# A change to a kernel

A Trainium2 kernel in Tile for eight cores. Each change is traced through the code before it is run; then its result is given, and at the end why.

## The inputs

From the reference program:

~~~python
D_MODEL = 1024
BATCH = 1
SEQ = 512
DEPTH = 1
D_FF = 2816
MLSTM_HEADS = 4
MLSTM_DQK = 128
MLSTM_DV = 256
MLSTM_CHUNK = 64
CONV_WIDTH = 4
FOX_HEADS = 16
FOX_DH = 64
FOX_BLOCK = 128
N_MOD = 9
EPS = 1e-6
MLSTM_QK = MLSTM_HEADS * MLSTM_DQK
MLSTM_V = MLSTM_HEADS * MLSTM_DV
FOX_W = FOX_HEADS * FOX_DH
MIX_SPLITS = (MLSTM_QK, MLSTM_QK, MLSTM_V, MLSTM_V, MLSTM_HEADS, MLSTM_HEADS, FOX_W, FOX_W, FOX_W, FOX_HEADS, D_MODEL, D_MODEL)
MIX_WIDTH = 2 * MLSTM_QK + 2 * MLSTM_V + 2 * MLSTM_HEADS + 3 * FOX_W + FOX_HEADS + 2 * D_MODEL
kernel_name = "hybrid_mlstm_fox_macaron_adaln"
_drawn_inputs = setup_float32
def setup_float32(seed: int = 0) -> dict:
    key = jax.random.key(0)
    ks = jax.random.split(key, 24)
    f32 = jnp.float32
    L = DEPTH
    D = D_MODEL
    def nrm(k, shape, scale):
        return jax.random.normal(k, shape, f32) * scale
    def gain(k, shape):
        return 1.0 + 0.05 * jax.random.normal(k, shape, f32)
    offs = _mix_offsets()
    b_mix = nrm(ks[9], (L, MIX_WIDTH), 0.02)
    b_mix = b_mix.at[:, offs[5]:offs[6]].add(jnp.linspace(3.0, 6.0, MLSTM_HEADS))
    b_mix = b_mix.at[:, offs[9]:offs[10]].add(jnp.linspace(2.0, 7.0, FOX_HEADS))
    return {
        "x": nrm(ks[0], (BATCH, SEQ, D), 1.0),
        "c": nrm(ks[1], (BATCH, D), 1.0),
        "w_ada": nrm(ks[2], (L, D, N_MOD * D), 0.5 * D ** -0.5),
        "b_ada": nrm(ks[3], (L, N_MOD * D), 0.02),
        "ffn1_norm_g": gain(ks[4], (L, D)),
        "ffn1_w_in": nrm(ks[5], (L, D, 2 * D_FF), D ** -0.5),
        "ffn1_w_out": nrm(ks[6], (L, D_FF, D), D_FF ** -0.5),
        "mix_norm_g": gain(ks[7], (L, D)),
        "w_mix": nrm(ks[8], (L, D, MIX_WIDTH), D ** -0.5),
        "b_mix": b_mix,
        "conv_w": nrm(ks[10], (L, CONV_WIDTH, 2 * MLSTM_QK), CONV_WIDTH ** -0.5),
        "conv_b": nrm(ks[11], (L, 2 * MLSTM_QK), 0.02),
        "mlstm_norm_g": gain(ks[12], (L, MLSTM_HEADS, MLSTM_DV)),
        "fox_q_norm_g": gain(ks[13], (L, FOX_HEADS, FOX_DH)),
        "fox_k_norm_g": gain(ks[14], (L, FOX_HEADS, FOX_DH)),
        "w_branch_a": nrm(ks[15], (L, MLSTM_V, D), MLSTM_V ** -0.5),
        "w_branch_b": nrm(ks[16], (L, FOX_W, D), FOX_W ** -0.5),
        "w_out": nrm(ks[17], (L, D, D), D ** -0.5),
        "ffn2_norm_g": gain(ks[18], (L, D)),
        "ffn2_w_in": nrm(ks[19], (L, D, 2 * D_FF), D ** -0.5),
        "ffn2_w_out": nrm(ks[20], (L, D_FF, D), D_FF ** -0.5),
    }
def setup_float32(seed=0):
    import zlib
    import numpy as np
    out = dict(_drawn_inputs(seed))
    spreads = {}
    factors = {'b_ada': 3.69,
     'ffn1_norm_g': 7.629,
     'mix_norm_g': 8.0,
     'conv_b': 64.0,
     'mlstm_norm_g': 44.7,
     'fox_q_norm_g': 8.0,
     'fox_k_norm_g': 8.0,
     'ffn2_norm_g': 7.689,
     'conv_w': 3.448}
    for name, (base, spread) in spreads.items():
        noise = np.random.default_rng([zlib.crc32(name.encode()), seed]).standard_normal(out[name].shape)
        drawn = base * np.exp(spread * noise) if base else spread * noise
        out[name] = __import__('jax').numpy.asarray(drawn.astype(out[name].dtype))
    for name, factor in factors.items():
        out[name] = (out[name] * factor).astype(out[name].dtype)
    return out
def setup_inputs():
    return {k: jnp.asarray(v).astype(jnp.bfloat16) for k, v in setup_float32(0).items()}
~~~

## The kernel

This version passes the check below. Parts that the changes do not touch are left out, as marked.

~~~python
import math
import concourse.bass as bass
from concourse import mybir
from concourse.masks import make_identity
BF = mybir.dt.bfloat16
HF = mybir.dt.float16
F32 = mybir.dt.float32
U32 = mybir.dt.uint32
I32 = mybir.dt.int32
AF = mybir.ActivationFunctionType
OP = mybir.AluOpType
AX = mybir.AxisListType
GROUPS = [list(range(8))]
CORES = ("core_a", "core_b", "hbm")
EPS = 1e-6
NEG = -1e30
BULK = 4
HT = 256
CH = ((0, 128), (128, 128), (256, 96))
def input_shard_spec():
    return {
        "ffn1_w_out": (None, CORES, None),
        "ffn2_w_out": (None, None, CORES),
        "w_out": (None, None, CORES),
    }
def kernel(tc, ins, outs):
    nc = tc.nc
    out = outs[0]
    pe, ve, sc, gp, sp = nc.tensor, nc.vector, nc.scalar, nc.gpsimd, nc.sync
    with (
# ... lines 31 to 34 left out
        tc.tile_pool(name="dram", bufs=1, space=bass.MemoryType.DRAM) as dp,
# ... lines 36 to 39 left out
    ):
        PE_ONLY = {mybir.EngineType.PE}
        DVE_ACT = {mybir.EngineType.DVE, mybir.EngineType.Activation}
        def small(shape, dt, name):
            t = pq.tile([128, 160], F32, name=name, tag="sm")
            if dt != F32:
                t = t[:].bitcast(dt)
            n = 1
            for i in shape[1:]:
                n *= i
            t = t[0:shape[0], 0:n]
            return t if len(shape) == 2 else t.rearrange("p (a b) -> p a b", a=shape[1])
        def mmt(name="mm"):
            return pm.tile([128, 512], F32, name=name, tag="mm")
        def exchange(dst, src, stream, a2a=False, pat=None):
            with tc.collective(replica_groups=GROUPS, shared_outs=[dst], sems=1, stream=stream) as cc:
                pat = {"rearrange": "R p S f -> S p R f"} if a2a else pat or {"repeat": "R p f -> S p R f"}
                inc = cc.remote_dma_broadcast_einops(dst, src, remote_sem=cc.sems[0], **pat)
                cc.wait_inc(cc.sems[0], inc, acquire=[dst])
        SYNC = mybir.DependencyInfo(mybir.DependencyClass.Sync, mybir.DependencyReason.DATA)
        big = []
        def bulk(dst, src, after=None):
            ins_ = sp.dma_start(out=dst, in_=src)
            if len(big) >= BULK:
                tc.add_manual_dep(ins_.ins, big[-BULK].ins.name, SYNC, reason="bulk loads in flight")
            if after is not None:
                tc.add_manual_dep(ins_.ins, after.ins.name, SYNC, reason="late loads")
            big.append(ins_)
            return ins_
        ones = kp.tile([128, 256], BF, name="ones")
        ve.memset(ones[:], 1.0)
        pid = sp.partition_id()
        onez = kp.tile([128, 16], F32, name="onez")
        ve.memset(onez[:], 0.0)
        ve.memset(onez[:, 8:9], 1.0)
        oneh = kp.tile([128, 8], F32, name="oneh")
        vc = kp.tile([8, 128], BF, name="vc")
        v1 = kp.tile([128, 128], BF, name="v1")
        v2 = kp.tile([128, 128], BF, name="v2")
        xt = [kp.tile([128, 1024], BF, name=f"xt{t}") for t in range(4)]
# ... lines 80 to 82 left out
        ident = kp.tile([128, 128], BF, name="ident")
# ... lines 84 to 89 left out
        def load_ada(name, first, per, after=None):
            t = wp.tile([128, 8, per * 128], BF, name=name, tag=name if per == 2 else "wa")
            src = wada[:, :, bass.ds(pid * (per * 128) + first * 128, per * 128)]
            for k in range(0, 8, 4):
                bulk(t[:, k:k + 4, :], src[:, k:k + 4, :], after)
            return t
        def load_w_in(n, between=()):
            t = wp.tile([128, 8, 2, 352], BF, name="wi_" + n)
            src = ins[n][0].rearrange("(k p) c -> p k c", p=128)
            for j in range(2):
                for x_ in between if j else ():
                    bulk(*x_)
                for k in range(0, 8, 4):
                    bulk(t[:, k:k + 4, j, :], src[:, k:k + 4, bass.ds(pid * 352 + 2816 * j, 352)])
            return t
        def load_w_out(n):
            t = wp.tile([128, 3, 1024], BF, name="wo_" + n)
            for ci, (c0, m) in enumerate(CH):
                bulk(t[:m, ci, :], ins[n][0, c0:c0 + m, :])
            return t
# ... lines 110 to 112 left out
        xo = kp.tile([128, 4, 128], BF, name="xo")
# ... lines 114 to 118 left out
        wT = wp.tile([128, 8, 4, 128], BF, name="wT")
        wK = wp.tile([128, 8, 768], BF, name="wK")
        graw = wp.tile([128, 9, 4], BF, name="graw")
        bK = wp.tile([128, 768], BF, name="bK")
        ve.memset(bK[:], 0.0)
        cbw = kp.tile([128, 2, 128], BF, name="cbw")
# ... lines 125 to 152 left out
        gm = kp.tile([128, 128], BF, name="gm")
        sp.dma_start(out=gm[:], in_=ins["mlstm_norm_g"].rearrange("a h d -> a (h d)")[0:1, bass.ds(pid * 128, 128)]
                     .broadcast_to([128, 128]))
        def warm(n):
            ps = mmt("warm")
            for _ in range(n):
                pe.matmul(ps[:, 0:256], lhsT=ones[:, 0:128], rhs=ones[:], start=True, stop=True)
# ... lines 160 to 164 left out
        identh = kp.tile([128, 128], HF, name="identh")
        ve.tensor_copy(out=identh[:], in_=ident[:])
        negh = kp.tile([128, 128], HF, name="negh")
        ve.memset(negh[:], -1.0)
        posh = kp.tile([128, 128], HF, name="posh")
        ve.memset(posh[:], 1.0)
        zerof = kp.tile([128, 256], F32, name="zerof")
        ve.memset(zerof[:], 0.0)
        def rsqrt(v, shape, name):
            p, n = shape
            y = tp.tile([128, n], F32, name="y_" + name, tag=f"rsy{n}")
            t = tp.tile([128, n], F32, name="t_" + name, tag=f"rst{n}")
            w = tp.tile([128, n], F32, name="w_" + name, tag=f"rsw{n}")
# ... lines 178 to 186 left out
        RS = 0.375
        mhalf = kp.tile([128, 2], F32, name="mhalf")
        ve.memset(mhalf[:], -0.5)
        def pool_rsqrt(v, name):
            y = tp.tile([128, 2], F32, name="r_" + name, tag="prs")
            gp.tensor_tensor(out=y[:], in0=v, in1=mhalf[:], op=OP.pow)
            return y
        pst = small([128, 8], BF, "pstc")
        pe.transpose(pst[:], vc[:], ident[0:8, 0:8])
        cth = kp.tile([128, 8], F32, name="cth")
        sc.activation(out=cth[:], in_=pst[:], func=AF.Tanh, scale=0.5)
        csil = kp.tile([128, 8], BF, name="csil")
        chalf = kp.tile([128, 8], F32, name="chalf")
        ve.tensor_scalar(out=chalf[:], in0=pst[:], scalar1=0.5, scalar2=None, op0=OP.mult)
        ve.scalar_tensor_tensor(out=csil[:], in0=cth[:], scalar=1.0, in1=chalf[:], op0=OP.add, op1=OP.mult)
        mod = kp.tile([128, 72], F32, name="mod")
        def ada_mine(w, per, name, eng):
# ... lines 204 to 208 left out
            mine = kp.tile([128, per], F32, name="mine_" + name)
            if eng is sc:
                sc.activation(out=mine[:], in_=ps[:, 0:per], func=AF.Copy)
            else:
                ve.tensor_copy(out=mine[:], in_=ps[:, 0:per])
            every = kp.tile([128, 8, per], F32, name="every_" + name)
            exchange(every[:], mine[:], "ada")
            return every
        def ada_mod(every, first, per):
            ve.tensor_tensor(out=mod[:, first:first + 8 * per], in0=every[:].rearrange("p a b -> p (a b)"),
                             in1=v1t[:, first:first + 8 * per], op=OP.add)
        def scale_of(first, row, name):
            t = kp.tile([128, 8], F32, name=name)
            ve.scalar_tensor_tensor(out=t[:], in0=mod[:, first:first + 8], scalar=1.0, in1=v1t[:, row:row + 8],
                                    op0=OP.add, op1=OP.mult)
            return t
        def own(cols, mul, name):
            t = kp.tile([128, 1], F32, name=name)
            junk = tp.tile([128, 8], F32, name="ownj", tag="ownj")
            ve.tensor_tensor_reduce(out=junk[:], in0=cols, in1=oneh[:], scale=mul, scalar=0.0, op0=OP.mult, op1=OP.add,
                                    accum_out=t[:])
            return t
        def gate_of(first, mul, name):
            return own(mod[:, first:first + 8], mul, name)
        u1h = [kp.tile([128, 8, HT], HF, name=f"u1{h}", tag=f"u13{h}") for h in range(2)]
        def x_stat(h):
            ss = tp.tile([128, 2], F32, name="ss", tag="ss")
# ... lines 236 to 238 left out
            ve.tensor_tensor_reduce(out=sq, in0=xt[2 * h + 1][:], in1=xt[2 * h + 1][:], scale=1.0, scalar=0.0,
                                    op0=OP.mult, op1=OP.add, accum_out=ss[:, 1:2])
            ve.tensor_scalar(out=ss[:], in0=ss[:], scalar1=1.0 / 1024, scalar2=EPS, op0=OP.mult, op1=OP.add)
            rs = rsqrt(ss[:], [128, 2], f"x{h}")
            dgs = []
            for j in range(2):
                dg = tp.tile([128, 128], HF, name="dg", tag=f"dg{j}")
                ve.tensor_scalar(out=dg[:], in0=identh[:], scalar1=rs[:, j:j + 1], scalar2=RS, op0=OP.mult, op1=OP.mult)
                dgs.append(dg)
            return dgs
        def x_norm(h, dgs):
            for k2 in range(4):
                ps = (pc.tile([128, 512], F32, name="xT", tag="sc") if k2 % 2 else
                      pv.tile([128, 512], F32, name="xT", tag="av"))
# ... lines 253 to 257 left out
                for i in range(2):
                    k = 2 * k2 + i
                    dst, src = u1h[h][:, k, :], ps[:, i * HT:(i + 1) * HT]
                    if k2 % 2:
                        sc.activation(out=dst, in_=src, func=AF.Identity, scale=A1[:, k:k + 1], bias=mod[:, k:k + 1])
                    else:
                        ve.tensor_scalar(out=dst, in0=src, scalar1=A1[:, k:k + 1], scalar2=mod[:, k:k + 1],
                                         op0=OP.mult, op1=OP.add)
        dgA = x_stat(0)
        ev1 = ada_mine(wa1, 2, "a1", sc)
        pst = small([128, 128], BF, "pst")
        pe.transpose(pst[:, 0:96], v1[0:96, :], ident[0:96, 0:96])
        v1t = kp.tile([128, 96], F32, name="v1t")
        ve.tensor_copy(out=v1t[:], in_=pst[:, 0:96])
        ada_mod(ev1, 0, 2)
        A1 = scale_of(8, 72, "A1")
        x_norm(0, dgA)
        warm(6)
        def ffn_up(rhs, wi, name, hooks={}, send=None):
            hid_t = tp.tile([128, 3, HT], HF, name="hid_" + name, tag="hid")
            pss, ths, got = [mmt() for _ in CH], [], []
            def cols(w, ci):
                if send is not None and ci < 2:
                    return w[:, 0:256].rearrange("p (c i) -> p i c", i=2)[:, ci, :]
                return w[:, CH[ci][0]:CH[ci][0] + CH[ci][1]]
            for j in range(2):
                for ci, (c0, n) in enumerate(CH):
                    if (j, ci) in hooks:
                        hooks[j, ci]()
                    ps = pss[ci]
                    for k in range(8):
                        pe.matmul(ps[:n, j * HT:(j + 1) * HT], lhsT=cols(wi[:, k, j, :], ci), rhs=rhs(k),
                                  start=(k == 0), stop=(k == 7))
                    if j == 0:
                        th = t1.tile([128, HT], F32, name="th", tag=f"th{ci}")
                        ths.append(th)
                        sc.activation(out=th[:n], in_=ps[:n, 0:HT], func=AF.Tanh, scale=0.5)
                        ve.scalar_tensor_tensor(out=th[:n], in0=th[:n], scalar=1.0, in1=ps[:n, 0:HT], op0=OP.add,
                                                op1=OP.mult)
                    else:
                        ve.scalar_tensor_tensor(out=hid_t[:n, ci, :], in0=ths[ci][:n], scalar=1.0 / 16,
                                                in1=ps[:n, HT:2 * HT], op0=OP.mult, op1=OP.mult)
                        if send is not None:
                            t = (tp.tile([128, 8, HT], HF, name="hg", tag="rcv") if ci == 2 else
                                 kp.tile([128, 8, HT], HF, name=f"hg{ci}", tag=f"ya{send}{ci}"))
                            got.append(t)
                            exchange(t[:n], hid_t[:n, ci, :], f"{'hfg'[ci]}{send}")
            return hid_t if send is None else got
        def ffn_down(h, hid_t, wo, name, hooks={}, dve=(2,)):
            send = tp.tile([128, 8, HT], BF, name="snd_" + name, tag="snd")
            for c2 in range(4):
                if c2 in hooks:
                    hooks[c2]()
                ps = mmt()
                for j in range(2):
                    c = 2 * c2 + j
# ... lines 314 to 316 left out
                src = ps[:].rearrange("p (j i) -> p j i", j=2)
                dst = send[:, 2 * c2:2 * c2 + 2, :]
                if c2 in dve:
                    ve.tensor_copy(out=dst, in_=src)
                else:
                    sc.activation(out=dst, in_=src, func=AF.Copy)
            recv = tp.tile([128, 8, HT], BF, name="rcv_" + name, tag="rcv")
            exchange(recv[:], send[:], f"h{h}", a2a=True, pat={"rearrange": "R p S i -> S p R i"})
            return recv
        def summed(recv, name):
            ps = pv.tile([128, HT], F32, name="sum_" + name, tag="av")
            for r in range(8):
                pe.matmul(ps[:], lhsT=ident[:], rhs=recv[:, r, :], start=(r == 0), stop=(r == 7))
            return ps
        def down_tile(name):
            return pv.tile([128, HT], F32, name="down_" + name, tag="av")
        def down_chunk(ps, got, wo, ci):
            n = CH[ci][1]
            for r in range(8):
                pe.matmul(ps[:], lhsT=wo[:n, r, ci, :], rhs=got[ci][:n, r, :], start=(ci == 0 and r == 0),
                          stop=(ci == 2 and r == 7))
        def residual(h, ps, gate, out):
            ve.scalar_tensor_tensor(out=out, in0=ps[:, 0:HT], scalar=gate[:, 0:1], in1=resv[h], op0=OP.mult, op1=OP.add)
        nrm = [{}, {}]
        def norm_send(h, A, name):
            xs = tp.tile([128, HT], BF, name="us", tag="us")
            ve.tensor_scalar(out=xs[:], in0=resv[h], scalar1=A[:, 0:1], scalar2=None, op0=OP.mult)
            xa = kp.tile([128, 8, HT], BF, name="xa_" + name, tag=f"xa{h}")
            exchange(xa[:], xs[:], f"h{h}")
            sq = tp.tile([128, HT], BF, name="nsq", tag="nsq")
            sc.activation(out=sq[:], in_=resv[h], func=AF.Square)
            nrm[h] = dict(xa=xa, sq=sq, name=name)
        def norm_stat(h):
            sq, name = nrm[h]["sq"], nrm[h]["name"]
            st = small([128, 2], F32, "st_" + name)
            for tt in range(2):
                pe.matmul(st[:, tt:tt + 1], lhsT=sq[:, tt * 128:(tt + 1) * 128], rhs=ones[:, 0:1], start=True, stop=True)
            ss = tp.tile([128, 2], F32, name="nss", tag="nss")
            ve.tensor_scalar(out=ss[:], in0=st[:], scalar1=1.0 / 1024, scalar2=EPS / 8, op0=OP.mult, op1=OP.add)
            sa = nrm[h]["sa"] = kp.tile([128, 8, 2], F32, name="sa_" + name)
            exchange(sa[:], ss[:], f"f{h}")
        def norm_scale(h):
            sa, name = nrm[h]["sa"], nrm[h]["name"]
            v = tp.tile([128, 2], F32, name="nv", tag="nv")
            ve.tensor_reduce(out=v[:], in_=sa[:].rearrange("p r t -> p t r"), axis=AX.X, op=OP.add)
            nrm[h]["rs"] = pool_rsqrt(v[:], name)
        def norm_dg(h):
            dgs = nrm[h]["dgs"] = []
            for j in range(2):
                dg = tp.tile([128, 128], HF, name="dg", tag=f"dg{j}")
                ve.tensor_scalar(out=dg[:], in0=identh[:], scalar1=nrm[h]["rs"][:, j:j + 1], scalar2=None, op0=OP.mult)
                dgs.append(dg)
        def norm_bc(h):
            ps = nrm[h]["bc"] = pv.tile([128, HT], F32, name="nbc", tag="av")
            for j in range(2):
                pe.matmul(ps[:, j * 128:(j + 1) * 128], lhsT=ones[:, 0:128], rhs=nrm[h]["dgs"][j][:], start=True, stop=True)
        def norm_u(h, sh, tag, act=True):
            xa, name = nrm[h]["xa"], nrm[h]["name"]
            rb = tp.tile([128, HT], HF, name="nrb", tag="nrb")
            ve.tensor_copy(out=rb[:], in_=nrm[h]["bc"][:])
            u = kp.tile([128, 8, HT], HF, name="u_" + name, tag=f"{tag}{h}")
            for k0 in (0, 4):
                ve.tensor_tensor(out=u[:, k0:k0 + 4, :], in0=xa[:, k0:k0 + 4, :],
                                 in1=rb[:].unsqueeze(1).broadcast_to([128, 4, HT]), op=OP.mult)
                for k in range(k0, k0 + 4):
                    if k % 2 and act:
                        sc.activation(out=u[:, k, :], in_=u[:, k, :], func=AF.Identity, bias=sh[:, k:k + 1])
                    else:
                        ve.tensor_scalar(out=u[:, k, :], in0=u[:, k, :], scalar1=sh[:, k:k + 1], scalar2=None, op0=OP.add)
            return u
        maskq = kp.tile([128, 128], BF, name="maskq")
        gp.memset(maskq[:], 0.0)
        gp.affine_select(out=maskq[:], in_=maskq[:], compare_op=OP.is_ge, fill=NEG, base=0,
                         pattern=[[-1, 128]], channel_multiplier=1)
        maskk = kp.tile([128, 128], BF, name="maskk")
# ... lines 392 to 394 left out
        nsel = kp.tile([128, 1], F32, name="nsel")
        ve.tensor_tensor(out=nsel[:], in0=ident[:, 1:2], in1=ident[:, 33:34], op=OP.add)
        ve.tensor_tensor(out=nsel[:], in0=nsel[:], in1=ident[:, 65:66], op=OP.add)
        wG = kp.tile([128, 9, 128], BF, name="wG")
        ve.memset(wG[:], 0.0)
        zc = [kp.tile([128, 3 + 512], BF, name=f"zc{j}") for j in range(2)]
        qk = [kp.tile([128, 512], BF, name=f"qk{j}") for j in range(2)]
        Q = [kp.tile([128, 512], HF, name=f"Q{j}") for j in range(2)]
        K = [kp.tile([128, 512], HF, name=f"K{j}") for j in range(2)]
# ... lines 404 to 410 left out
        KR = (slice(0, 97), slice(0, 128))
        vm = kp.tile([128, 4, 257], HF, name="vm")
        vf = kp.tile([128, 4, 2, 65], HF, name="vf")
        gp.memset(vm[:, :, 256:257], 1.0)
        gp.memset(vf[:, :, :, 64:65], 1.0)
        so = kp.tile([128, 4, 128], HF, name="so")
        tg = kp.tile([128, 2, 512], HF, name="tg")
        Frow = kp.tile([128, 512], F32, name="Frow")
        Mrow = kp.tile([128, 512], F32, name="Mrow")
        acol = kp.tile([128, 4], F32, name="acol")
        emc = kp.tile([128, 4], F32, name="emc")
        v2t = kp.tile([128, 14], F32, name="v2t")
        diag = kp.tile([128, 8, 128], BF, name="diag")
        hb = kp.tile([128, 2], F32, name="hb")
        gq = kp.tile([128, 1], F32, name="gq")
        def mixer_setup():
            pst = small([128, 128], BF, "pst3")
            pe.transpose(pst[:, 0:14], v2[0:14, :], ident[0:14, 0:14])
            ve.tensor_copy(out=v2t[:], in_=pst[:, 0:14])
            for j in range(8):
                sc.activation(out=diag[:, j, :], in_=ident[:], func=AF.Copy, scale=v2t[:, j:j + 1])
            ve.tensor_scalar(out=hb[:], in0=v2t[:, 10:12], scalar1=0.5, scalar2=None, op0=OP.mult)
            ve.tensor_scalar(out=gq[:], in0=v2t[:, 12:13], scalar1=0.125, scalar2=None, op0=OP.mult)
            for p0, j in ((32, 1), (96, 0), (64, 2), (0, 3)):
                gp.tensor_copy(out=wG[:, 0:8, p0:p0 + 2], in_=graw[:, 0:8, j:j + 1].broadcast_to([128, 8, 2]))
                gp.tensor_copy(out=wG[0:1, 8, p0:p0 + 2], in_=graw[0:1, 8, j:j + 1].broadcast_to([1, 2]))
        hidA = ffn_up(lambda k: u1h[0][:, k, :], wi1, "f10")
        res = kp.tile([128, 512], F32, name="res")
        resv = [res[:, h * HT:(h + 1) * HT] for h in range(2)]
        pst = pc.tile([128, 512], BF, name="pst2", tag="sc")
        for t in range(4):
# ... lines 442 to 446 left out
        x_norm(1, dgB)
        ada_mod(ev2, 16, 3)
        mods, u2 = [gate_of(16, 4.0, "G1"), own(scale_of(32, 80, "A2f")[:], 1.0, "A2")], []
        def sum_a():
            ps = summed(rcvA, "f10")
            residual(0, ps, mods[0], resv[0])
            norm_send(0, mods[1], "n20")
        hidB = ffn_up(lambda k: u1h[1][:, k, :], wi1, "f11", {(0, 1): sum_a, (0, 2): lambda: norm_stat(0),
                                                                   (1, 0): mixer_setup,
                                                                   (1, 2): lambda: norm_scale(0)})
        G1, A2 = mods[0:2]
        rcvB = ffn_down(1, hidB, wo1, "f11", {0: lambda: norm_dg(0), 1: lambda: norm_bc(0),
                                              2: lambda: u2.append(norm_u(0, mod[:, 24:32], "u2", act=False))}, dve=())
        def gates_mm(h):
            u = u2[h]
            z = mmt("gz")
            for k in range(8):
                pe.matmul(z[:, 0:HT], lhsT=wG[:, k, :], rhs=u[:, k, :], start=(k == 0), stop=False)
            last = pe.matmul(z[:, 0:HT], lhsT=wG[:, 8, :], rhs=ones[:, 0:HT], start=False, stop=True)
            zi = t1.tile([128, HT], F32, name="gzi", tag="gzi")
            sc.activation(out=zi[:], in_=z[:, 0:HT], func=AF.Copy)
            return zi, last
        rows = [{}, {}]
        def gates_ln(h, zi):
            na = t1.tile([128, HT], F32, name="gna", tag="gna")
            ve.scalar_tensor_tensor(out=na[:], in0=zi[:], scalar=-1.0, in1=zi[:], op0=OP.mult, op1=OP.min)
            sc.activation(out=na[:], in_=na[:], func=AF.Exp)
            sc.activation(out=na[:], in_=na[:], func=AF.Ln, bias=1.0)
            rows[h].update(zi=zi, na=na)
        def gates_sum(h):
            hs = slice(h * HT, (h + 1) * HT)
            ls = t1.tile([128, HT], F32, name="gls", tag="gls")
            ve.scalar_tensor_tensor(out=ls[:], in0=rows[h]["zi"][:], scalar=0.0, in1=rows[h]["na"][:], op0=OP.min,
                                    op1=OP.subtract)
            ini = 0.0 if h == 0 else Frow[:, HT - 1:HT]
            ve.tensor_tensor_scan(out=Frow[:, hs], data0=ls[:], data1=zerof[:], initial=ini, op0=OP.add, op1=OP.add)
            hi = t1.tile([128, HT], HF, name="ghi", tag="ghi")
            sc.activation(out=hi[0:66], in_=Frow[0:66, hs], func=AF.Copy)
            rows[h].update(hi=hi)
        def gates_max(h):
            hs = slice(h * HT, (h + 1) * HT)
            a = t1.tile([128, HT], F32, name="ga", tag="ga")
            r = slice(32, 34)
            ve.tensor_tensor(out=a[r], in0=rows[h]["zi"][96:98], in1=Frow[r, hs], op=OP.subtract)
            ini = 0.0 if h == 0 else Mrow[r, HT - 1:HT]
            ve.tensor_tensor_scan(out=Mrow[r, hs], data0=a[r], data1=a[r], initial=ini, op0=OP.max, op1=OP.max)
            him = t1.tile([128, HT], HF, name="ghim", tag="ghim")
            hia = t1.tile([128, HT], HF, name="ghia", tag="ghia")
            sc.activation(out=hia[r], in_=a[r], func=AF.Copy)
            sc.activation(out=him[r], in_=Mrow[r, hs], func=AF.Copy)
            rows[h].update(a=a, him=him, hia=hia)
        def gates_parts(h):
            hs = slice(h * HT, (h + 1) * HT)
            r = slice(32, 34)
            q = rows[h]
            q["parts"] = []
            for n, x, f in (("gM", q["him"], Mrow[r, hs]), ("gA", q["hia"], q["a"][r]), ("gF", q["hi"], Frow[r, hs])):
                t = t1.tile([128, HT], HF, name=n, tag=n)
                ve.scalar_tensor_tensor(out=t[r], in0=x[r], scalar=nsel[r], in1=f, op0=OP.mult, op1=OP.subtract)
                q["parts"].append(t)
        def gates_k(h):
            hs = slice(h * HT, (h + 1) * HT)
            for j, rr in ((0, slice(64, 66)), (1, slice(0, 2))):
                ve.scalar_tensor_tensor(out=K[j][rr, hs], in0=rows[h]["hi"][rr], scalar=nsel[rr], in1=Frow[rr, hs],
                                        op0=OP.mult, op1=OP.subtract)
        def gate_cols(h):
            r = slice(32, 34)
            nM, na, nF = rows[h]["parts"]
            pcol = small([128, 4], F32, "pcol")
            for j in range(2):
                js = slice(j * 128, (j + 1) * 128)
                pe.matmul(pcol[:, j:j + 1], lhsT=na[r, js], rhs=negh[r, 0:1], start=True, stop=True)
                pe.matmul(pcol[:, 2 + j:3 + j], lhsT=nF[r, js], rhs=negh[r, 0:1], start=True, stop=False)
                pe.matmul(pcol[:, 2 + j:3 + j], lhsT=nM[r, js], rhs=negh[r, 0:1], start=False, stop=True)
            ve.tensor_scalar(out=acol[:, 2 * h:2 * h + 2], in0=pcol[:, 0:2], scalar1=math.log(0.25 / math.sqrt(128.0)),
                             scalar2=None, op0=OP.add)
            sc.activation(out=emc[:, 2 * h:2 * h + 2], in_=pcol[:, 2:4], func=AF.Exp, scale=-1.0)
        def project_qk(h):
            u = u2[h]
            ps = mmt()
            for j in range(2):
                for k in range(8):
                    pe.matmul(ps[:, j * HT:(j + 1) * HT], lhsT=wT[:, k, j, :], rhs=u[:, k, :],
                              start=(k == 0), stop=(k == 7))
            return ps
        def zc_copy(h, ps):
            for j in range(2):
                sc.activation(out=zc[j][:, 3 + h * HT:3 + (h + 1) * HT], in_=ps[:, j * HT:(j + 1) * HT],
                              func=AF.Identity, bias=v2t[:, 8 + j:9 + j])
        fox, xqs = [None, None], [None, None]
        def tok_mm(h, tt, c0, n):
            ps = mmt()
            u = u2[h]
            for k in range(8):
                i_ = pe.matmul(ps[:, 0:n], lhsT=u[:, k, tt * 128:(tt + 1) * 128], rhs=wK[:, k, c0:c0 + n],
                               start=(k == 0), stop=False)
            pe.matmul(ps[:, 0:n], lhsT=ones[:, 0:128], rhs=bK[:, c0:c0 + n], start=False, stop=True)
            return ps, i_
        def tok_qk(h, tt):
            if tt == 0:
                fox[h] = (tp.tile([128, 2, 4], F32, name="fss", tag="fss"), [])
            return tok_mm(h, tt, 512, 256)
        def tok_qk_post(h, tt, p2):
            ss, qkn = fox[h]
            sq = tp.tile([128, 256], F32, name="fsq", tag="fsq")
            sc.activation(out=sq[:], in_=p2[:, 0:256], func=AF.Square)
            zf = tp.tile([128, 256], F32, name="zf", tag="zf")
            sc.activation(out=zf[:], in_=p2[:, 0:256], func=AF.Copy)
            ve.tensor_reduce(out=ss[:, tt, :], in_=sq[:].rearrange("p (a d) -> p a d", a=4), axis=AX.X, op=OP.add)
            qkn.append(zf)
        def tok_v(h, tt):
            return tok_mm(h, tt, 0, 512)[0]
        def tok_v_post(h, tt, p1):
            T = 2 * h + tt
            to = tp.tile([128, 128], HF, name="to", tag="to")
            sc.activation(out=to[:], in_=p1[:, 256:384], func=AF.Tanh, scale=0.5)
            sc.activation(out=vf[:, T, :, 0:64], in_=p1[:, 384:512].rearrange("p (a d) -> p a d", a=2), func=AF.Copy)
            sc.activation(out=vm[:, T, 0:256], in_=p1[:, 0:256], func=AF.Copy)
            ve.scalar_tensor_tensor(out=so[:, T, :], in0=to[:], scalar=1.0, in1=gm[:], op0=OP.add, op1=OP.mult)
        def conv_mm(h):
            pss = []
            for j in range(2):
                ps = mmt()
                for i in range(4):
                    pe.matmul(ps[:, 0:HT], lhsT=diag[:, 4 * j + i, :], rhs=zc[j][:, h * HT + i:h * HT + i + HT],
                              start=(i == 0), stop=False)
                pe.matmul(ps[:, 0:HT], lhsT=cbw[:, j, :], rhs=ones[:], start=False, stop=True)
                pss.append(ps)
            return pss
        def conv_post(h, pss):
            hs = slice(h * HT, (h + 1) * HT)
            ths = []
            for j in range(2):
                th = tp.tile([128, HT], BF, name="cth2", tag="cth2")
                sc.activation(out=th[:], in_=pss[j][:, 0:HT], func=AF.Tanh, scale=0.5)
                ths.append(th)
            for j in range(2):
                ve.scalar_tensor_tensor(out=qk[j][:, hs], in0=ths[j][:], scalar=1.0, in1=pss[j][:, 0:HT], op0=OP.add,
                                        op1=OP.mult)
        def project_gg(h):
            u = u2[h]
            hs = slice(h * HT, (h + 1) * HT)
            ps = mmt()
            for j in range(2):
                for k in range(8):
                    pe.matmul(ps[:, j * HT:(j + 1) * HT], lhsT=wT[:, k, 2 + j, :], rhs=u[:, k, :],
                              start=(k == 0), stop=(k == 7))
            return ps
        def gg_post(h, ps):
            hs = slice(h * HT, (h + 1) * HT)
            for j in range(2):
                sc.activation(out=tg[:, j, hs], in_=ps[:, j * HT:(j + 1) * HT], func=AF.Tanh, scale=0.5,
                              bias=hb[:, j:j + 1])
        def fox_qk(h):
            ss, qkn = fox[h]
            v = tp.tile([128, 8], F32, name="fv", tag="fv")
            ve.tensor_scalar(out=v[:], in0=ss[:].rearrange("p a b -> p (a b)"), scalar1=1.0 / 64, scalar2=EPS,
                             op0=OP.mult, op1=OP.add)
            rs = rsqrt(v[:], [128, 8], f"fx{h}")
            xqs[h] = []
            for tt in range(2):
                xq = tp.tile([128, 4, 64], HF, name="xq", tag="xq")
                xqs[h].append(xq)
                ve.scalar_tensor_tensor(out=xq[:], in0=rs[:, 4 * tt:4 * tt + 4].unsqueeze(2).broadcast_to([128, 4, 64]),
                                        scalar=RS, in1=qkn[tt][:].rearrange("p (a d) -> p a d", a=4),
                                        op0=OP.mult, op1=OP.mult)
        def fox_t(h):
            hs = slice(h * HT, (h + 1) * HT)
            pt = pc.tile([128, 2, HT], HF, name="pt", tag="sc")
            for tt in range(2):
                xq = xqs[h][tt]
                for j in range(2):
                    pe.transpose(pt[:, j, tt * 128:(tt + 1) * 128],
                                 xq[:, 2 * j:2 * j + 2, :].rearrange("p a d -> p (a d)"), identh[:])
            return pt
        def fox_t_post(h, pt):
            hs = slice(h * HT, (h + 1) * HT)
            for j, rr in ((0, slice(0, 64)), (1, slice(64, 128))):
                sc.activation(out=K[j][rr, hs], in_=pt[rr, 1, :], func=AF.Copy, scale=v2t[rr, 13:14])
            for j, rr in ((0, slice(0, 64)), (1, slice(64, 128))):
                ve.tensor_scalar(out=Q[j][rr, hs], in0=pt[rr, 0, :], scalar1=gq[rr], scalar2=None, op0=OP.mult)
        mcs, pTs, fTs, ys_ = [None] * 2, [None] * 2, [None] * 2, [None] * 2
        def fox_max(h):
            mc = mcs[h] = tp.tile([128, 4], HF, name="mc", tag="mc")
            for j in range(2):
                for tt in range(2):
                    T = 2 * h + tt
                    n = (T + 1) * 128
                    ps = pc.tile([128, 512], F32, name="s1", tag="sc")
                    pe.matmul(ps[:, 0:n], lhsT=Q[j][KR[j], T * 128:(T + 1) * 128], rhs=K[j][KR[j], 0:n],
                              start=True, stop=False)
                    pe.matmul(ps[:, n - 128:n], lhsT=ident[:], rhs=maskq[:], start=False, stop=True)
                    ve.tensor_reduce(out=mc[:, 2 * j + tt:2 * j + tt + 1], in_=ps[:, 0:n], axis=AX.X, op=OP.max,
                                     negate=True)
        def mlstm_scores(h):
            r = slice(32, 34)
            nb = 2 * h + 2
            bc = mmt("bc")
            pe.matmul(bc[:].rearrange("p (a b c) -> p a b c", a=2, b=2), lhsT=posh[r, :],
                      rhs=rows[h]["parts"][0][r].rearrange("p (a c) -> p a c", a=2).unsqueeze(2)
                      .broadcast_to([2, 2, 2, 128]), start=True, stop=False)
            pe.matmul(bc[:, 0:128], lhsT=ident[:], rhs=maskk[:], start=False, stop=False)
            pe.matmul(bc[:, 384:512], lhsT=ident[:], rhs=maskk[:], start=False, stop=True)
            pT = pTs[h] = []
            for s in range(nb):
                d = tp.tile([128, HT], BF, name="dm", tag="dm")
                ps = pc.tile([128, 512], F32, name="s2", tag="sc")
                if s < 2 * h:
                    lo, src = 0, bc[:, 128:384]
                elif s == 2 * h:
                    lo, src = 0, bc[:].rearrange("p (a b) -> p a b", a=2)[:, :, 0:128]
                else:
                    lo, src = 128, bc[:, 384:512]
                dst = d[:, lo:HT]
                if s == 2 * h:
                    dst = dst.rearrange("p (a b) -> p a b", a=2)
                sc.activation(out=dst, in_=src, func=AF.Exp, bias=acol[:, s:s + 1])
                pe.matmul(ps[:, lo:HT], lhsT=qk[1][:, s * 128:(s + 1) * 128], rhs=qk[0][:, h * HT + lo:(h + 1) * HT],
                          start=True, stop=True)
                p = t1.tile([128, HT], BF, name=f"pm{s}", tag=f"pm{s}")
                ve.tensor_tensor(out=p[:, lo:HT], in0=ps[:, lo:HT], in1=d[:, lo:HT], op=OP.mult)
                pT.append(p)
        def fox_max_rows(h):
            hs = slice(h * HT, (h + 1) * HT)
            pr = small([128, HT], HF, "pr")
            for j, r0 in ((0, 96), (1, 32)):
                for tt in range(2):
                    pe.transpose(pr[r0:r0 + 1, tt * 128:(tt + 1) * 128], mcs[h][:, 2 * j + tt:2 * j + tt + 1], identh[:])
                ve.tensor_copy(out=Q[j][r0:r0 + 1, hs], in_=pr[r0:r0 + 1, :])
        mv = [{}, {}]
        def mv_mm(h):
            ys_[h] = tp.tile([128, 2, 256], HF, name="y", tag="y")
            av = mv[h]["av"] = []
            for tt in range(2):
                ps = pv.tile([128, 512], F32, name="av", tag="av")
                T = 2 * h + tt
                for s in range(T + 1):
                    pe.matmul(ps[:, 0:257], lhsT=pTs[h][s][:, tt * 128:(tt + 1) * 128], rhs=vm[:, s, :],
                              start=(s == 0), stop=(s == T))
                av.append(ps)
        def mv_den(h):
            av = mv[h]["av"]
            den = tp.tile([128, 2], F32, name="den", tag="den")
            for tt in range(2):
                ve.tensor_copy(out=den[:, tt:tt + 1], in_=av[tt][:, 256:257])
            cc = mv[h]["cc"] = tp.tile([128, 2], F32, name="cc", tag="cc")
            ve.scalar_tensor_tensor(out=cc[:], in0=den[:], scalar=-1.0, in1=den[:], op0=OP.mult, op1=OP.max)
            ve.tensor_tensor(out=cc[:], in0=cc[:], in1=emc[:, 2 * h:2 * h + 2], op=OP.max)
            ve.reciprocal(out=cc[:], in_=cc[:])
            hss = mv[h]["hss"] = tp.tile([128, 2], F32, name="hss", tag="hss")
            for tt in range(2):
                sq = tp.tile([128, 256], BF, name="hsq", tag="hsq")
                sc.activation(out=sq[:], in_=av[tt][:, 0:256], func=AF.Square, scale=cc[:, tt:tt + 1],
                              accum_out=hss[:, tt:tt + 1])
        def mv_y(h):
            av, cc, hss = mv[h]["av"], mv[h]["cc"], mv[h]["hss"]
            y = ys_[h]
            ve.tensor_scalar(out=hss[:], in0=hss[:], scalar1=1.0 / 256, scalar2=EPS, op0=OP.mult, op1=OP.add)
            rs = pool_rsqrt(hss[:], f"h{h}")
            ve.scalar_tensor_tensor(out=cc[:], in0=rs[:], scalar=0.5, in1=cc[:], op0=OP.mult, op1=OP.mult)
            for tt in range(2):
                ve.scalar_tensor_tensor(out=y[:, tt, 0:128], in0=av[tt][:, 0:128], scalar=cc[:, tt:tt + 1],
                                        in1=so[:, 2 * h + tt, :], op0=OP.mult, op1=OP.mult)
        def fox_scores(h, heads=(0, 1)):
            fT = fTs[h] = fTs[h] or [[], []]
            for j in heads:
                for s in range(2 * h + 2):
                    lo = 128 if s == 2 * h + 1 else 0
                    ps = pc.tile([128, 512], F32, name="s3", tag="sc")
                    pe.matmul(ps[:, lo:HT], lhsT=K[j][KR[j], s * 128:(s + 1) * 128],
                              rhs=Q[j][KR[j], h * HT + lo:(h + 1) * HT], start=True, stop=(s < 2 * h))
                    if s >= 2 * h:
                        pe.matmul(ps[:, lo:lo + 128], lhsT=ident[:], rhs=maskk[:], start=False, stop=True)
                    p = t1.tile([128, HT], BF, name=f"pf{j}{s}", tag=f"pf{j}{s}")
                    sc.activation(out=p[:, lo:HT], in_=ps[:, lo:HT], func=AF.Exp)
                    fT[j].append(p)
        def fox_values(h):
            y = ys_[h]
            for tt in range(2):
                T = 2 * h + tt
                ps = (pc.tile([128, 2, 65], F32, name="fav", tag="sc") if tt else small([128, 2, 65], F32, "fav"))
                for j in range(2):
                    for s in range(T + 1):
                        pe.matmul(ps[:, j, :], lhsT=fTs[h][j][s][:, tt * 128:(tt + 1) * 128], rhs=vf[:, s, j, :],
                                  start=(s == 0), stop=(s == T))
                rc = tp.tile([128, 2], F32, name="rc", tag="rc")
                ve.reciprocal(out=rc[:], in_=ps[:, :, 64])
                ve.tensor_tensor(out=y[:, tt, 128:256].rearrange("p (a d) -> p a d", a=2), in0=ps[:, :, 0:64],
                                 in1=rc[:].unsqueeze(2).broadcast_to([128, 2, 64]), op=OP.mult)
        yas = [[None, None], [None, None]]
        def gather_y(h, j):
            y = ys_[h]
            yt = pc.tile([128, HT], HF, name="yt", tag="sc")
            for tt in range(2):
                pe.transpose(yt[:, tt * 128:(tt + 1) * 128], y[:, tt, j * 128:(j + 1) * 128], identh[:])
            ys = tp.tile([128, HT], HF, name="ys", tag=f"ys{j}")
            ve.tensor_copy(out=ys[:], in_=yt[:])
            yas[h][j] = kp.tile([128, 8, HT], HF, name=f"ya{h}{j}")
            exchange(yas[h][j][:], ys[:], (f"h{h}", f"f{h}")[j])
        merged = [None, None]
        def merge_branch(h, j):
            if merged[h] is None:
                merged[h] = mmt() if h == 0 else pc.tile([128, 512], F32, name="mb", tag="sc")
            ps = merged[h]
            for k in range(8):
                pe.matmul(ps[:, j * HT:(j + 1) * HT], lhsT=wbr[:, j, k, :], rhs=yas[h][j][:, k, :],
                          start=(k == 0), stop=(k == 7))
        def merge(h):
            hs = slice(h * HT, (h + 1) * HT)
            ps = merged[h]
            m0 = tp.tile([128, HT], F32, name="m0", tag="fsq")
            m1 = tp.tile([128, HT], F32, name="m1", tag="zf")
            mg = tp.tile([128, HT], HF, name="mg", tag="mg")
            ve.scalar_tensor_tensor(out=m0[:], in0=tg[:, 0, hs], scalar=1.0, in1=ps[:, 0:HT], op0=OP.add, op1=OP.mult)
            ve.scalar_tensor_tensor(out=m1[:], in0=tg[:, 1, hs], scalar=1.0, in1=ps[:, HT:512], op0=OP.add, op1=OP.mult)
            ve.tensor_tensor(out=mg[:], in0=m0[:], in1=m1[:], op=OP.add)
            return mg
        def merge_send(h, mg):
            mga = tp.tile([128, 8, HT], HF, name="mga", tag="rcv")
            exchange(mga[:], mg[:], f"h{h}")
            return mga
        def merge_out(h, mga):
            ps = mmt("mo")[:, 0:HT]
            for k in range(8):
                pe.matmul(ps, lhsT=wout[:, k, :], rhs=mga[:, k, :], start=(k == 0), stop=(k == 7))
            return ps
        def finish(h, ps):
            x3 = tp.tile([128, HT], BF, name="x3", tag="x3")
            residual(h, ps, G3, x3[:])
            return x3
        def finish_out(h, x3):
            oa = kp.tile([128, 2, 8, 128], BF, name=f"oa{h}", tag=f"u2{h}")
            for tt in range(2):
                pt = pc.tile([128, 128], BF, name="ot", tag="sc")
                pe.transpose(pt[:], x3[:, tt * 128:(tt + 1) * 128], ident[:])
                os_ = tp.tile([128, 128], BF, name="os", tag="os")
                ve.tensor_copy(out=os_[:], in_=pt[:])
                exchange(oa[:, tt], os_[:], f"{'hf'[tt]}{h}")
                t0 = h * HT + tt * 128
                sp.dma_start(out=out[0, t0:t0 + 128, :].rearrange("p (r f) -> p r f", r=8), in_=oa[:, tt])
# ... lines 787 to 792 left out
        zc_copy(0, pq0)
        residual(1, summed(rcvB, "f11"), G1, resv[1])
        norm_send(1, A2, "n21")
        p20, _ = tok_qk(0, 0)
        gates_sum(0)
        norm_stat(1)
        p21, mark = tok_qk(0, 1)
        wa3 = load_ada("wa3", 40, 4, after=mark)
        wbr = tp.tile([128, 2, 8, 128], BF, name="wbr", tag="snd")
# ... lines 802 to 805 left out
        wout = tp.tile([128, 8, 128], BF, name="wout", tag="snd")
        bulk(wout[:], ins["w_out"][0].rearrange("(k p) f -> p k f", p=128))
        wi2 = load_w_in("ffn2_w_in")
        wo2 = wp.tile([128, 8, 3, 128], BF, name="wo2")
# ... lines 810 to 815 left out
        tok_qk_post(0, 1, p21)
        norm_scale(1)
        pcv = conv_mm(0)
        gates_parts(0)
        norm_dg(1)
        norm_bc(1)
        tok_v_post(0, 0, p10)
        conv_post(0, pcv)
        pgg = project_gg(0)
        u2.append(norm_u(1, mod[:, 24:32], "u2"))
        gg_post(0, pgg)
        gate_cols(0)
        fox_qk(0)
        gates_k(0)
        man.__exit__(None, None, None)
        p11 = tok_v(0, 1)
        zi, _ = gates_mm(1)
        tok_v_post(0, 1, p11)
        gates_ln(1, zi)
        mlstm_scores(0)
        pt = fox_t(0)
        fox_t_post(0, pt)
        pq1 = project_qk(1)
        zc_copy(1, pq1)
        fox_max(0)
        ev3 = ada_mine(wa3, 4, "a3", sc)
        p20, _ = tok_qk(1, 0)
        tok_qk_post(1, 0, p20)
        fox_max_rows(0)
        mv_mm(0)
        fox_scores(0)
        mv_den(0)
        p21, _ = tok_qk(1, 1)
        gates_sum(1)
        gates_max(1)
        tok_qk_post(1, 1, p21)
        fox_values(0)
        gather_y(0, 1)
        mv_y(0)
        gates_parts(1)
        fox_qk(1)
        pcv = conv_mm(1)
        gather_y(0, 0)
        conv_post(1, pcv)
        gates_k(1)
        p10 = tok_v(1, 0)
        gate_cols(1)
        merge_branch(0, 1)
        mlstm_scores(1)
        pt = fox_t(1)
        fox_t_post(1, pt)
        tok_v_post(1, 0, p10)
        merge_branch(0, 0)
        mgaA = merge_send(0, merge(0))
        p11 = tok_v(1, 1)
        ada_mod(ev3, 40, 4)
        G2 = gate_of(40, 0.5, "G2")
        A3 = own(scale_of(56, 88, "A3f")[:], 1.0, "A3")
        G3 = gate_of(64, 4.0, "G3")
        fox_max(1)
        tok_v_post(1, 1, p11)
        man = tc.manual_schedule(engines=DVE_ACT)
        man.__enter__()
        mv_mm(1)
        fox_max_rows(1)
        moA = merge_out(0, mgaA)
        fox_scores(1, (0,))
        residual(0, moA, G2, resv[0])
        norm_send(0, A3, "n30")
        mv_den(1)
        fox_scores(1, (1,))
        norm_stat(0)
        mv_y(1)
        gather_y(1, 0)
        fox_values(1)
        gather_y(1, 1)
        norm_scale(0)
        pgg = project_gg(1)
        norm_dg(0)
        norm_bc(0)
        u30 = norm_u(0, mod[:, 48:56], "u13")
        gg_post(1, pgg)
        late = []
        def branch_b():
            merge_branch(1, 1)
            late.append(merge_send(1, merge(1)))
        gotA = ffn_up(lambda k: u30[:, k, :], wi2, "f20", {
            (0, 1): lambda: merge_branch(1, 0), (0, 2): branch_b}, send=0)
        residual(1, merge_out(1, late[0]), G2, resv[1])
        norm_send(1, A3, "n31")
        dA = down_tile("f20")
        down_chunk(dA, gotA, wo2, 0)
        norm_stat(1)
        down_chunk(dA, gotA, wo2, 1)
        down_chunk(dA, gotA, wo2, 2)
        x3 = finish(0, dA)
        norm_scale(1)
        norm_dg(1)
        finish_out(0, x3)
        norm_bc(1)
        u31 = norm_u(1, mod[:, 48:56], "u13")
        gotB = ffn_up(lambda k: u31[:, k, :], wi2, "f21", send=1)
        dB = down_tile("f21")
        for ci in range(3):
            warm(4)
            down_chunk(dB, gotB, wo2, ci)
        finish_out(1, finish(1, dB))
        man.__exit__(None, None, None)
        man_pe.__exit__(None, None, None)
~~~

## The check

Each version is built for the chip and then run in the instruction-level simulator with its race detector on. The run must end, and the outputs must be finite and agree with the reference within bounds. A version can fail by a data race, a semaphore race, a deadlock, NaN or inf, wrong values, a read of memory that it has not written, or a refusal by the build. The simulator fills memory that was never written with NaN and refuses most reads of bytes that still belong to an earlier tile. Tile gives a tile its slot at its first write; tiles of one tag take their slots in the order in which the code first writes them, while other ready work may be reordered; a deadlock over slots is found when the kernel is built.

## Change 1, to the kernel above

~~~diff
--- before.py
+++ after.py
@@ -366,14 +366,14 @@
                 dg = tp.tile([128, 128], HF, name="dg", tag=f"dg{j}")
                 ve.tensor_scalar(out=dg[:], in0=identh[:], scalar1=nrm[h]["rs"][:, j:j + 1], scalar2=None, op0=OP.mult)
                 dgs.append(dg)
-        def norm_bc(h):
-            ps = nrm[h]["bc"] = pv.tile([128, HT], F32, name="nbc", tag="av")
+        def norm_bc(h, ps=None):
+            ps = nrm[h]["bc"] = ps if ps is not None else pv.tile([128, HT], F32, name="nbc", tag="av")[:]
             for j in range(2):
                 pe.matmul(ps[:, j * 128:(j + 1) * 128], lhsT=ones[:, 0:128], rhs=nrm[h]["dgs"][j][:], start=True, stop=True)
         def norm_u(h, sh, tag, act=True):
             xa, name = nrm[h]["xa"], nrm[h]["name"]
             rb = tp.tile([128, HT], HF, name="nrb", tag="nrb")
-            ve.tensor_copy(out=rb[:], in_=nrm[h]["bc"][:])
+            ve.tensor_copy(out=rb[:], in_=nrm[h]["bc"])
             u = kp.tile([128, 8, HT], HF, name="u_" + name, tag=f"{tag}{h}")
             for k0 in (0, 4):
                 ve.tensor_tensor(out=u[:, k0:k0 + 4, :], in0=xa[:, k0:k0 + 4, :],
@@ -693,16 +693,19 @@
             ve.scalar_tensor_tensor(out=cc[:], in0=den[:], scalar=-1.0, in1=den[:], op0=OP.mult, op1=OP.max)
             ve.tensor_tensor(out=cc[:], in0=cc[:], in1=emc[:, 2 * h:2 * h + 2], op=OP.max)
             ve.reciprocal(out=cc[:], in_=cc[:])
+        def mv_sq(h):
+            av, cc = mv[h]["av"], mv[h]["cc"]
             hss = mv[h]["hss"] = tp.tile([128, 2], F32, name="hss", tag="hss")
             for tt in range(2):
                 sq = tp.tile([128, 256], BF, name="hsq", tag="hsq")
                 sc.activation(out=sq[:], in_=av[tt][:, 0:256], func=AF.Square, scale=cc[:, tt:tt + 1],
                               accum_out=hss[:, tt:tt + 1])
+        def mv_r(h):
+            hss = mv[h]["hss"]
+            ve.tensor_scalar(out=hss[:], in0=hss[:], scalar1=1.0 / 256, scalar2=EPS, op0=OP.mult, op1=OP.add)
+            mv[h]["rs"] = pool_rsqrt(hss[:], f"h{h}")
         def mv_y(h):
-            av, cc, hss = mv[h]["av"], mv[h]["cc"], mv[h]["hss"]
-            y = ys_[h]
-            ve.tensor_scalar(out=hss[:], in0=hss[:], scalar1=1.0 / 256, scalar2=EPS, op0=OP.mult, op1=OP.add)
-            rs = pool_rsqrt(hss[:], f"h{h}")
+            av, cc, rs, y = mv[h]["av"], mv[h]["cc"], mv[h]["rs"], ys_[h]
             ve.scalar_tensor_tensor(out=cc[:], in0=rs[:], scalar=0.5, in1=cc[:], op0=OP.mult, op1=OP.mult)
             for tt in range(2):
                 ve.scalar_tensor_tensor(out=y[:, tt, 0:128], in0=av[tt][:, 0:128], scalar=cc[:, tt:tt + 1],
@@ -845,10 +848,12 @@
         mv_mm(0)
         fox_scores(0)
         mv_den(0)
+        mv_sq(0)
         p21, _ = tok_qk(1, 1)
         gates_sum(1)
         gates_max(1)
         tok_qk_post(1, 1, p21)
+        mv_r(0)
         fox_values(0)
         gather_y(0, 1)
         mv_y(0)
@@ -861,46 +866,49 @@
         p10 = tok_v(1, 0)
         gate_cols(1)
         merge_branch(0, 1)
+        merge_branch(0, 0)
+        mgaA = merge_send(0, merge(0))
+        ada_mod(ev3, 40, 4)
+        G2 = gate_of(40, 0.5, "G2")
+        A3 = own(scale_of(56, 88, "A3f")[:], 1.0, "A3")
+        G3 = gate_of(64, 4.0, "G3")
         mlstm_scores(1)
         pt = fox_t(1)
         fox_t_post(1, pt)
         tok_v_post(1, 0, p10)
-        merge_branch(0, 0)
-        mgaA = merge_send(0, merge(0))
         p11 = tok_v(1, 1)
-        ada_mod(ev3, 40, 4)
-        G2 = gate_of(40, 0.5, "G2")
-        A3 = own(scale_of(56, 88, "A3f")[:], 1.0, "A3")
-        G3 = gate_of(64, 4.0, "G3")
-        fox_max(1)
-        tok_v_post(1, 1, p11)
+        moA = merge_out(0, mgaA)
         man = tc.manual_schedule(engines=DVE_ACT)
         man.__enter__()
+        tok_v_post(1, 1, p11)
+        residual(0, moA, G2, resv[0])
+        norm_send(0, A3, "n30")
+        fox_max(1)
+        norm_stat(0)
         mv_mm(1)
         fox_max_rows(1)
-        moA = merge_out(0, mgaA)
+        mv_den(1)
         fox_scores(1, (0,))
-        residual(0, moA, G2, resv[0])
-        norm_send(0, A3, "n30")
-        mv_den(1)
+        norm_scale(0)
         fox_scores(1, (1,))
-        norm_stat(0)
+        mv_sq(1)
+        norm_dg(0)
+        norm_bc(0, mmt("nbc")[:, 0:HT])
+        pgg = project_gg(1)
+        mv_r(1)
+        fox_values(1)
+        gather_y(1, 1)
         mv_y(1)
         gather_y(1, 0)
-        fox_values(1)
-        gather_y(1, 1)
-        norm_scale(0)
-        pgg = project_gg(1)
-        norm_dg(0)
-        norm_bc(0)
+        warm(6)
         u30 = norm_u(0, mod[:, 48:56], "u13")
         gg_post(1, pgg)
         late = []
         def branch_b():
-            merge_branch(1, 1)
+            merge_branch(1, 0)
             late.append(merge_send(1, merge(1)))
         gotA = ffn_up(lambda k: u30[:, k, :], wi2, "f20", {
-            (0, 1): lambda: merge_branch(1, 0), (0, 2): branch_b}, send=0)
+            (0, 1): lambda: merge_branch(1, 1), (0, 2): branch_b}, send=0)
         residual(1, merge_out(1, late[0]), G2, resv[1])
         norm_send(1, A3, "n31")
         dA = down_tile("f20")
~~~

### Trace

1. The hunks, in order.
 - `norm_bc` takes an optional `ps`; by default it takes `pv` tag "av" as an AP. `norm_u` reads `nrm[h]["bc"]` without `[:]`.
 - `mv_den` loses its Square loop to `mv_sq` (tags "hss", "hsq"). `mv_y` loses the scale/EPS step and the pow to `mv_r` (tag "prs", kept in `mv[h]["rs"]`).
 - Half 0: `mv_sq(0)` follows `mv_den(0)`, and `mv_r(0)` precedes `fox_values(0)`.
 - Half 1: `merge_branch(0, 0)`, `merge_send(0, ...)` and the `ev3` work move before `mlstm_scores(1)`; `merge_out(0, ...)` moves before the manual block.
 - `tok_v_post(1, 1, ...)` and `fox_max(1)` move into the block, whose contents are reordered.
 - `norm_bc(0)` uses tag "mm"; `warm(6)` is added; `gather_y(1, 1)` and `merge_branch(1, 1)` now precede their j=0 partners.

2. Do the operands of the new `norm_bc` hold? `mmt("nbc")[:, 0:HT]` is [128, 256] F32, 1 KiB in one 2 KiB bank. The slices `ps[:, j * 128:(j + 1) * 128]` cover columns 0-127 and 128-255. The AP has the form that `merge_out` returns and `residual` slices. The conditional binds `ps` and the dictionary entry to one object, so early calls write and read the "av" tile as before. `rb` is a VectorE copy from PSUM to SBUF, which is legal.

3. Is every value of the split `mv_` functions written before it is read? `mv_den` writes `cc` by `reciprocal`. `mv_sq` reads it as ScalarE scale and writes columns 0 and 1 of `hss` through `accum_out`. `mv_r` scales `hss` in place, and the pow reads it. `mv_y` reads `mv[h]["rs"]`, then overwrites `cc`. For both halves the calls run den, sq, r, y. The overwrite of `cc` comes after the Square that reads it, and Tile tracks that WAR edge. The pow runs on GpSimd on SBUF operands only.

4. Can the longer-lived "prs" tile collide? Half 0: r_h0 is first written in `mv_r(0)` and last read in `mv_y(0)`; `fox_values(0)` and `gather_y(0, 1)` between them allocate no "prs". Half 1: r_n30 is born in `norm_scale(0)` and last read in `norm_dg(0)`; r_h1 is born later, in `mv_r(1)`. Even one slot suffices.

5. "av" slots. `mv_mm(1)` takes two tiles, both read until `mv_y(1)`. A third "av" tile from `norm_bc(0)` before `mv_y(1)` could have closed a wait cycle with only two slots, but the call passes `mmt("nbc")[:, 0:HT]`. The next "av" tiles are dA and then nbc for half 1, both after `mv_y(1)`. The two older tiles are freed by `mv_y(0)`, before the block. No wait points backwards.

6. "mm" slots. The bufs line is left out. `ffn_up` holds `[mmt() for _ in CH]`, three tiles, at once, so at least three exist; take three. First writes run p10, merged[0], bc, p11, mo, nbc, pgg, warm, pss.
 - p10, merged[0] and bc fill three slots. p11 needs one back: `merge(0)` frees merged[0], reading only matmuls issued earlier.
 - mo needs the next: the exponentials of `mlstm_scores(1)` free bc, or `tok_v_post(1, 0, p10)` frees p10. Both stand before the block and need no later PE work.
 - nbc, pgg and warm make three; p11 and mo are freed by `tok_v_post(1, 1, p11)` and `residual(0, moA, ...)`, the block's first entries.
 - The three pss tiles follow. warm has no reader and frees after its matmuls; the `rb` copy frees nbc; `gg_post` frees pgg and stands before `ffn_up` in ACT order. The cycle is not there.

7. Do the manual orders lock against PE order, taking PE too as code order? DVE runs so, residual, xs, four `fox_max` reductions, ss, the pr copies, den, v, dg, hss, `fox_values`, the j=1 copy, `mv_y`, the j=0 copy, rb. PE runs mo, the `fox_max` matmuls, st, `mv_mm`, pr, scores, nbc, pgg, fav, yt twice, warm. residual needs mo, which PE issues first. st needs the ACT Square of `norm_send`, which needs residual; it stands in ACT before the fox exponentials. pr needs the "sm" slot of st, freed by ss, which precedes the pr copies in DVE. `norm_scale(0)` waits on the "f0" exchange sent after ss. nbc waits on dg, which waits on the GpSimd pow of v. Each edge goes backwards in code.

8. "sc" and "sm" pairs. Each s1 is freed by its reduction, each s3 by its exponential, yt by the ys copy. fav with tt=0 takes "sm" after pr was copied; fav with tt=1 takes "sc". merged[1] takes "sc" in the hook at (0, 1) and is freed by `merge(1)` at (0, 2). No other "sc" tile is first written between. Nothing stays held across a needed allocation.

9. Does moving `fox_max(1)` past `tok_v_post(1, 1, ...)` read anything early? It reads Q and K, filled by `fox_t_post(1, pt)` and `gates_k(1)`, both before. `fox_max_rows(1)` still overwrites rows 96 and 32 afterwards. `mv_mm(1)` reads vm block 3, written in `tok_v_post(1, 1, p11)`, above it. acol and emc for half 1 come from `gate_cols(1)`.

10. Does j=1 first spoil y or the merge? `fox_values(1)` writes y columns 128:256 for both tt before `gather_y(1, 1)` transposes them; `mv_y(1)` writes 0:128 before `gather_y(1, 0)`. In merged[1], k=0 of the j=0 group clears the bank's bits after the j=1 group has ended; by the PSUM page of the Trainium skill `first_mm` clears bits, not data. Columns 256:512 survive, and `merge(1)` reads after both groups.

11. Moved merge of half 0 and ada work. `merge(0)` needs both `yas[0]` gathers and tg, written by `gg_post(0, pgg)`. Its tag "zf" comes after `fox_qk(1)`, which reads the held zf tiles. `ev3` was exchanged earlier, G2 and A3 precede the residual, and the "h0" order stays gather, merge_send, norm_send. On "f0" it stays gather, norm_stat. The streams of the half-1 gathers differ ("h1", "f1"), so swapping them reorders neither stream; `merge_send(1, ...)` still follows on "h1".

12. Inside `ada_mine` and `rsqrt` lines are left out, but neither is changed. `warm(6)` reads only `ones` and writes its own bank, and space in SBUF does not grow.

13. Forecast: no fault was met. The riskiest new access is nbc in an "mm" bank, kept while pgg and warm also take slots; `ve.tensor_copy(out=rb[:], in_=nrm[h]["bc"])` and the `gg_post` that follows release them before the three pss tiles are needed. The version should pass.

Verdict before the run: it passes the check (chance of passing: 88 in 100).

### Result

The version passed the check.

## Why change 1 passed

A near version deadlocked:

~~~text
concourse.bass_interp.DeadlockException: Deadlock detected!
Tile nbc_1536 (needed by I-1537, InstMatmult from kernel.py::372) is waiting for a slot of tag 'av' of pool 'pav' (bufs=2); all of that tag's slots are held by av_1464, av_1468.
If the tiles on a line above must be live at the same time, raise bufs= for their tag or give some of them another tag.
Core 0, ins I-1538, InstMatmult from kernel.py::372 deadlocked waiting for instruction I-1537, InstMatmult from kernel.py::372 to start in instruction I-1538
Core 0, ins I-1540, InstMatmult from kernel.py::592 deadlocked waiting for instruction I-1538, InstMatmult from kernel.py::372 to start in instruction I-1540
[cut]
~~~

From that version to this one:

~~~diff
--- before.py
+++ after.py
@@ -367,6 +367,6 @@
                 ve.tensor_scalar(out=dg[:], in0=identh[:], scalar1=nrm[h]["rs"][:, j:j + 1], scalar2=None, op0=OP.mult)
                 dgs.append(dg)
-        def norm_bc(h):
-            ps = nrm[h]["bc"] = pv.tile([128, HT], F32, name="nbc", tag="av")
+        def norm_bc(h, ps=None):
+            ps = nrm[h]["bc"] = ps if ps is not None else pv.tile([128, HT], F32, name="nbc", tag="av")[:]
             for j in range(2):
                 pe.matmul(ps[:, j * 128:(j + 1) * 128], lhsT=ones[:, 0:128], rhs=nrm[h]["dgs"][j][:], start=True, stop=True)
@@ -374,5 +374,5 @@
             xa, name = nrm[h]["xa"], nrm[h]["name"]
             rb = tp.tile([128, HT], HF, name="nrb", tag="nrb")
-            ve.tensor_copy(out=rb[:], in_=nrm[h]["bc"][:])
+            ve.tensor_copy(out=rb[:], in_=nrm[h]["bc"])
             u = kp.tile([128, 8, HT], HF, name="u_" + name, tag=f"{tag}{h}")
             for k0 in (0, 4):
@@ -894,5 +894,5 @@
         mv_sq(1)
         norm_dg(0)
-        norm_bc(0)
+        norm_bc(0, mmt("nbc")[:, 0:HT])
         pgg = project_gg(1)
         mv_r(1)
~~~

The change could most easily have broken on the two "av" slots in half 1. `mv_mm(1)` fills both, and `mv_y(1)` reads them last. `norm_bc(0)` now stands before `mv_y(1)`. The call `norm_bc(0, mmt("nbc")[:, 0:HT])` takes an "mm" tile instead, and the default branch in `norm_bc` is skipped.

The near version called plain `norm_bc(0)`. Its message says nbc_1536 waits for tag 'av' (bufs=2), all slots held by av_1464 and av_1468; these are likely the two `mv_mm(1)` tiles. I-1538 waits for I-1537, and I-1540, likely the first matmul of `project_gg(1)`, waits for I-1538. The cut part likely closes the cycle: in the manual DVE order `mv_y(1)` follows the `fox_values(1)` operations and the copy of `gather_y(1, 1)`, whose matmuls and transposes come after nbc on PE.

The rule, from the message, is that a tile's first write waits for a slot of its tag. The order comes from the code. Before the change, `norm_bc(0)` on "av" was safe because `mv_y(1)` preceded it. The near build gave no program, so nothing reached a chip.

The trace in hindsight. Step 5 decided it: it names the third "av" tile before `mv_y(1)`, the wait cycle with two slots, and the `mmt("nbc")` argument that avoids it. Steps 6 and 7 rested on left-out lines: the slot count of "mm" was bounded from below by the three tiles of `ffn_up`, PE was taken in code order, and "sm" was treated as tight. Step 12 left the bodies of `ada_mine` and `rsqrt` open. The message fixes "av" at two slots, which step 5 had only supposed, and its waits agree with PE in code order there. The pass settles that the "mm" slots suffice in this build.

To carry over. When a PSUM tile's first write is moved ahead of the last read of tiles that fill its tag, check whether that read, in its engine's fixed order, needs PE work issued after the moved write.
